# A change to a kernel

A Trainium2 kernel in raw Bass. Each change is traced through the code before it is run; then its result is given, and at the end why.

## The inputs

From the reference program:

~~~python
D_MODEL = 1024
BATCH = 1
SEQ = 256
DEPTH = 2
GRID_W = 64
MEM_LEN = 256
HEAD_DIM = 64
DA_HEADS = 4
DA_VDIM = 2 * HEAD_DIM
DA_QK = DA_HEADS * 2 * HEAD_DIM
DA_V = DA_HEADS * DA_VDIM
Q_BLOCK = 128
NA_HEADS = 8
NA_W = NA_HEADS * HEAD_DIM
NA_WIN_ROWS = 8
NA_WIN_COLS = 16
NA_QCOLS = 16
NA_KCOLS = 32
SC_W = 512
SC_K = 3
N_BRANCH = 3
BRANCH_W = 512
IN_SPLITS = (DA_QK, DA_QK, DA_V, NA_W, NA_W, NA_W, SC_W, SC_W, SC_W, N_BRANCH * D_MODEL)
IN_COLS = 7680
XA_HEADS = 4
XA_DIM = D_MODEL // XA_HEADS
D_FF = 2816
FFN_K = 3
ROPE_THETA = 10000.0
LN_EPS = 1e-5
D_MIX = D_MODEL
GLA_HEADS = 4
GLA_DK = 64
GLA_DV = 128
GLA_QK = GLA_HEADS * GLA_DK
GLA_WIDTH = GLA_HEADS * GLA_DV
GLA_LOWRANK = 16
GLA_TAU = 16.0
GLA_CHUNK = 64
SSD_HEADS = 8
SSD_HEADDIM = 64
SSD_WIDTH = SSD_HEADS * SSD_HEADDIM
SSD_GROUPS = 2
SSD_STATE = 64
SSD_BC = SSD_GROUPS * SSD_STATE
SSD_CONV = 4
SSD_CONV_DIM = SSD_WIDTH + 2 * SSD_BC
SSD_CHUNK = 128
D_FF_2 = 3584
N_EXPERTS = 8
TOP_K = 2
EPS = 1e-6
def setup_inputs(seed=0):
    out = dict(first_inputs(seed))
    for name, value in second_inputs(seed + 1).items():
        if name != "x":
            out[name + "_2"] = value
    return out
def setup_inputs(seed=0):
    import zlib
    import numpy as np
    out = dict(_drawn_inputs(seed))
    spreads = {}
    factors = {'lam_q1': 3.766,
     'lam_q2': 4.191,
     'lam_k2': 5.825,
     'subln_g': 8.0,
     'rpb': 8.0,
     'ffn_conv_b': 7.385,
     'norm1_w_2': 3.745,
     'gla_a_b_2': 5.076,
     'gla_norm_w_2': 8.0,
     'conv_b_2': 6.269,
     'ssd_norm_w_2': 26.762,
     'norm2_w_2': 3.473,
     'final_norm_w_2': 23.072,
     'd_skip_2': 30.057}
    for name, (base, spread) in spreads.items():
        noise = np.random.default_rng([zlib.crc32(name.encode()), seed]).standard_normal(out[name].shape)
        drawn = base * np.exp(spread * noise) if base else spread * noise
        out[name] = __import__('jax').numpy.asarray(drawn.astype(out[name].dtype))
    for name, factor in factors.items():
        out[name] = (out[name] * factor).astype(out[name].dtype)
    return out
~~~

## The kernel

This version passes the check below. Parts that the changes do not touch are left out, as marked.

~~~python
import math
from contextlib import ExitStack, contextmanager
import numpy as np
import concourse.bass as bass
from concourse import mybir
F32 = mybir.dt.float32
F32R = mybir.dt.float32r
ALU = mybir.AluOpType
ACT = mybir.ActivationFunctionType
AX = mybir.AxisListType
P = 128
TOK = 256
D = 1024
KD = D // P
DEPTH = 2
ALPHA = (2.0 * DEPTH) ** 0.25
SLOTS = 9
CH = 2048
# ... lines 19 to 35 left out
NARROW = 40
POOL_LOW = range(3, 14)
DT_AT = 32
class Follow:
    def __init__(self, eng, own, given=()):
        self.eng, self.own, self.last = eng, own, own
        self.here, self.followed = {s.name: 1 for s in given}, set()
    def now(self, sem):
        return self.here.get(sem.name, 0)
    def bump(self, sem, by=1):
        self.followed.add(sem.name)
        self.here[sem.name] = self.here.get(sem.name, 0) + by
    def next(self, sem, by=1):
        self.bump(sem, by)
        return self.now(sem)
    def count(self, sem):
        self.last = sem if sem is not None else self.own
        self.bump(self.last)
        return self.last
    @contextmanager
    def trip(self, per):
# ... lines 57 to 61 left out
            BAD.append((per, wrong))
        for s in set(per) - self.followed:
            self.here[s] = start.get(s, 0) + per[s]
C_ID, C_ROT, C_COS, C_SIN, C_TRI, C_BAN, C_DIAG, C_WIN, C_HALF, C_EPS1, C_EPS2, C_ONE, C_IOTA = (
    0, 128, 256, 512, 768, 896, 1024, 1152, 1216, 1218, 1219, 1220, 1221)
C_ALL = C_IOTA + P
A_LNG, A_LNB, A_SUB, A_SCW, A_FF, A_LAM0, A_LAM1, A_LAMV = 0, 24, 48, 49, 61, 149, 150, 151
A_ALL = A_LAMV + 256
B_N1, B_N2, B_ADA, B_AB, B_GN, B_CW, B_CB, B_DTB, B_ALOG, B_DS, B_SN = 0, 8, 16, 64, 66, 67, 91, 97, 105, 113, 117
B_ALL = B_SN + 4
LAYER1 = {
# ... lines 73 to 117 left out
def program(nc, io):
    w_in, w_branch, w_mix, xa_q, xa_kv, xa_o, ffn_in, ffn_out = (
        io[n] for n in ("w_in", "w_branch", "w_mix_out", "xa_q", "xa_kv", "xa_o", "ffn_w_in", "ffn_w_out"))
    with ExitStack() as ctx:
# ... lines 122 to 125 left out
        def sem(name):
            return ctx.enter_context(nc.semaphore(name))
        def tiles(ap, k):
            return ap.rearrange("p (k t) -> p k t", k=k)
# ... lines 130 to 137 left out
        merged = tiles(work[:, CH:2 * CH], KD)
        bias = work[:, 0:3072].rearrange("p (h j c) -> p h j c", h=8, j=6)
        memT = sb("memT", KD, TOK)
        kb = sb("kb", 4, TOK)
# ... lines 142 to 145 left out
        scores = sb("scores", 2, 512)
        probs = sb("probs", 2, 512)
        const = sb("const", C_ALL)
# ... lines 149 to 151 left out
        par2 = [par[:, l * B_ALL:(l + 1) * B_ALL] for l in range(DEPTH)]
# ... lines 153 to 172 left out
        with ExitStack() as loads:
            with ExitStack() as twin:
                xs = [in_scope(twin, n, KD, TOK, dt=F32R) for n in ("xs_hi", "xs_lo")]
# ... lines 176 to 185 left out
            with ExitStack() as mixer:
                qa, ka, qb, gb, gc, hc = (in_scope(mixer, n, 4, TOK) for n in ("qa", "ka", "qb", "gb", "gc", "hc"))
# ... lines 188 to 205 left out
        ident = const[:, C_ID:C_ID + P]
# ... lines 207 to 209 left out
        eps1, eps2, one = (const[:, c:c + 1] for c in (C_EPS1, C_EPS2, C_ONE))
        banks = ctx.enter_context(nc.psum_tensor("bank", [P, 8, 512], F32))
        bank = [banks[:, b, :] for b in range(8)]
        alr = scores[:, 1, 0:TOK]
# ... lines 214 to 216 left out
        ktok = [hc[:, 2 * m:2 * m + 2, :] for m in range(2)]
        att = flat[:, 4096:5120].rearrange("p (a h t) -> p a h t", a=2, h=4)
        spare = [[qhalf[a][m][:, :, :].rearrange("p k t -> p (k t)") for m in range(2)] for a in range(2)]
        states = spare[0][0][:, 0:768].rearrange("p (n j v) -> p n j v", n=3, j=2)
        cmg, btok, state = tiles(spare[0][1][:, 0:512], 2), spare[0][1][:, 512:640], spare[1][0][:, 0:512]
# ... lines 222 to 227 stand in the diff
        logit, best, placef, pair = small[:, 0:16], small[:, 16:32], small[:, 32:48], small[:, 48:56]
        htok = work[:, CH:2 * CH].rearrange("p (t d) -> p t d", t=2)
        ye = memT[:, 4:8, :].rearrange("p k t -> p (k t)")
        select, weigh = (tiles(kb[:, i, :], 2) for i in range(2))
        esilu, eact = flat[:, 0:EC], flat[:, 1024:1024 + EC]
        both = tiles(banks[:, 6:8, :].rearrange("p b c -> p (b c)")[:, 0:EC], ETILES)
        back = kb[:, 2, :]
        slots = const[:, C_IOTA:C_IOTA + P]
        w_loaded = [sem(f"w_loaded{s}") for s in range(6)]
        w_used = [sem(f"w_used{s}") for s in range(6)]
        bank_full = [sem(f"bank_full{b}") for b in range(8)]
        bank_free = [sem(f"bank_free{b}") for b in range(8)]
        tensor_step, vector_step, scalar_step, pool_step = (sem(n + "_step") for n in ("tensor", "vector", "scalar", "pool"))
        inputs_in, mem_in, par_in, bias_in, par2_in = (sem(n) for n in ("inputs_in", "mem_in", "par_in", "bias_in", "par2_in"))
# ... lines 242 to 256 left out
        mod_scaled, folded, mods_full, mods_taken = sem("mod_scaled"), sem("folded"), sem("mods_full"), sem("mods_taken")
# ... lines 258 to 260 left out
        product_ready, act_hi_ready = ([sem(f"{n}{i}") for i in range(2)] for n in ("product_ready", "act_hi_ready"))
        part_hi, part_done, gate_silu, turn_ready, turned, eact_hi_ready, eact_ready = (sem(n) for n in (
# ... lines 263 to 271 stand in the diff
            "conv_in", "conv_silu", "dt_ln", "dta_ready", "seg_ready", "seg_exp", "ssd_in", "state_in"))
        back_full, back_free, result_full, result_free, part_taken = (sem(n) for n in (
# ... lines 274 to 278 left out
        free = w_used + bank_free + [result_free, down_done]
# ... lines 280 to 339 left out
        def _(sp):
# ... lines 341 to 345 left out
            def load(pieces, s, loaded=w_loaded, apart=None):
# ... lines 347 to 352 left out
                dst = tiles(ring(s)[:, 0:k * n], k)
# ... lines 354 to 407 left out
        def _(pool):
# ... lines 409 to 419 left out
            pool.wait_ge(windows_out, 16 * DEPTH)
# ... lines 421 to 426 left out
            for l in range(DEPTH):
                with f.trip(LAYERS[l]):
# ... lines 429 to 431 left out
                    pool.dma_start(par[:, :], io["par1"][l]).then_inc(par_in, 16)
                    for side in range(2):
                        for h in range(8):
                            at = io["windows"][l, :, h, 1 - side:7 - side, 63:127]
                            src = bass.AP(at.tensor, at.offset, [[8 * 7 * 127 - 1, 64], [127, 6], [1, 64]])
                            pool.wait_ge(chunk_done, CHUNKS * l + 3 + (8 * side + h) * 10 // 16)
                            pool.dma_start(bias[64 * side:64 * side + 64, h], src).then_inc(bias_in, 16)
                    pool.wait_ge(mean_ready, f.now(mean_ready) + 2)
                    f.bump(mean_ready, 3)
# ... lines 441 to 443 left out
            f.bump(x_ready)
# ... lines 445 to 450 stand in the diff
                pool.wait_ge(chunk_hi, count + 1)
                pool.wait_ge(chunk_lo, count)
                pool.tensor_tensor(ring_low[:, at, 0:n], ring(at)[:, 0:n], high[:, 0:n].bitcast(F32), ALU.subtract).then_inc(chunk_lo, 1)
# ... lines 454 to 460 left out
            def experts():
                for e in range(EXPERTS):
                    for c, (kind, step, i) in enumerate(PARTS):
# ... lines 464 to 466 left out
                        if c % 4 == 3:
                            pool.wait_ge(part_hi, f.now(part_hi))
                            pool.tensor_tensor(ew_lo[:, h, 0:n], ring(c % 6)[:, 0:n], ew_hi[:, h, 0:n].bitcast(F32),
                                               ALU.subtract).then_inc(w_used[c % 6], 1)
# ... lines 471 to 474 left out
            for q in range(4):
                pool.wait_ge(answer_ready, q + 1)
                pool.dma_start(kpn(io["out"])[:, 2 * q:2 * q + 2, :], yT[:, 2 * q:2 * q + 2, :]).then_inc(out_done, 16)
            pool.wait_ge(out_done, 64)
        @block.tensor
        def _(pe):
            f = Follow(pe, tensor_step, free)
            spent = []
            def mm(out, lhsT, rhs, start, stop, done=None, **kw):
                ins = nc.tensor.matmul(out, lhsT, rhs, start=start, stop=stop, **kw)
                if done is not None:
                    ins.then_inc(f.count(done), 1)
                elif spent:
                    ins.then_inc(f.count(w_used[spent.pop()]), 1)
            def open_bank(b):
                pe.wait_ge(bank_free[b], f.now(bank_free[b]))
                f.bump(bank_free[b])
# ... lines 492 to 500 left out
            def three(b, i, x, k=KD, turned=False, order=None, before=None, mixer=False):
                count, at, high = mixer_place(l, i)[0:3] if mixer else (CHUNKS * l + i, SLOT_OF[i % 4], highs[i % 3])
                pe.wait_ge(chunk_lo, count + 1)
                open_bank(b)
                wh, wl = tiles(high[:, 0:k * CW], k), tiles(ring_low[:, at, 0:k * CW], k)
                order = order or [(p, t, j) for j in range(2) for t in range(k) for p in range(3)]
                released = max(n for n, (p, t, j) in enumerate(order) if p < 2)
                for n, (p, t, j) in enumerate(order):
                    if before is not None:
                        before(p, t, j)
                    w, y, cols, out = wl if p == 2 else wh, x[p == 1], slice(j * P, (j + 1) * P), bank[b][:, j * TOK:(j + 1) * TOK]
                    lhsT, rhs = (y[:, t, cols], w[:, t, :]) if turned else (w[:, t, cols], y[:, t, :])
                    if n == released:
                        nc.tensor.matmul(out, lhsT, rhs, start=False, stop=False, skip_group_check=True).then_inc(chunk_done, 1)
                    else:
                        end = n == len(order) - 1
                        mm(out, lhsT, rhs, n == 0, end, bank_full[b] if end else None, skip_group_check=True)
                spent.append(at)
# ... lines 519 to 541 left out
            def modulation(at, folds, first, full=False):
                for n in folds:
                    for j in range(2):
                        ins = nc.tensor.matmul(bank[at][:, 2 * (n - first) + j:2 * (n - first) + j + 1], fold(n)[:, j * P:(j + 1) * P], one,
# ... lines 546 to 548 left out
            def taken(b):
                pe.wait_ge(bank_free[b], f.now(bank_free[b]))
# ... lines 551 to 578 left out
            def turn_probs(u, n):
# ... lines 580 to 582 left out
                for i in range(n):
                    ins = nc.tensor.transpose(bank[b][:, i * P:(i + 1) * P], probs[:, u % 2, i * P:(i + 1) * P], ident)
# ... lines 585 to 786 left out
            for l in range(DEPTH):
                if l == 0:
                    pe.wait_ge(mods_taken, DEPTH)
                    norm_var((4, 6))
                else:
                    modulation(3, range(29, 33), 24)
                    norm_var((0, 2), (0, 8), lambda: modulation(3, range(33, 36), 24, True))
                    pe.wait_ge(mods_taken, DEPTH + 2)
                three_normed(0, 0, mixer=True)
                for b in (1, 2):
                    three(b, b, xs, mixer=True)
                narrow(3)
                three(0, 4, xs, mixer=True)
                pe.wait_ge(rows_ready, l + 1)
# ... lines 801 to 814 stand in the diff
                    mm(bank[5][:, 8 * c:8 * c + 8], tri, dta[:, c, :], True, True)
                mm(bank[5][:, 16:24], ones[:, :], dta[:, 0, :], True, True, bank_full[5])
                for q in range(4):
                    open_bank(q)
                    for i in range(4):
# ... lines 820 to 825 stand in the diff
                    open_bank(2 + t)
                    for j in range(4):
                        ins = nc.tensor.transpose(bank[2 + t][:, j * P:(j + 1) * P], qb[:, j, t * P:(t + 1) * P], ident)
                    ins.then_inc(f.count(bank_full[2 + t]), 1)
                open_bank(1)
                nc.tensor.transpose(bank[1][:, 0:P], ka[:, 0, 0:P], ident).then_inc(f.count(bank_full[1]), 1)
                pe.wait_ge(gla_in, f.next(gla_in))
                open_bank(0)
                for t in range(2):
                    for j in range(2):
                        ins = nc.tensor.transpose(bank[0][:, (2 * t + j) * P:(2 * t + j + 1) * P], ktail[:, j, t * P:(t + 1) * P], ident)
                ins.then_inc(f.count(bank_full[0]), 1)
# ... lines 838 to 843 left out
                open_bank(1)
                for c in range(2):
                    for g in range(2):
                        mm(bank[1][:, (2 * c + g) * P:(2 * c + g + 1) * P], ka[:, 0, c * P:(c + 1) * P], cmg[:, g, c * P:(c + 1) * P],
                           True, True, bank_full[1] if (c, g) == (1, 1) else None)
# ... lines 849 to 856 stand in the diff
                        for m in range(2):
                            h = 2 * j + m
# ... lines 859 to 861 left out
                open_bank(2)
                mm(bank[2][:, :], btok, xw, True, True, bank_full[2])
                three(7, 9, xs, mixer=True)
                taken(5)
# ... lines 866 to 878 left out
                for j in range(2):
                    open_bank(2 + j)
                    for i in range(2):
                        for m in range(2):
                            h = 4 * j + 2 * i + m
                            for c in range(2):
                                out = bank[2 + j][64 * m:64 * m + 64, i * TOK + c * P:i * TOK + (c + 1) * P]
                                mm(out, vb[:, c, h * 64:h * 64 + 64], seg[:, c, h, :], True, c == 0, skip_group_check=True)
# ... lines 887 to 893 stand in the diff
                           normed_sum if (h, t) == (3, 1) else None)
                pe.wait_ge(normed_sq, f.next(normed_sq))
                taken(2)
                for t in range(2):
                    for j in range(4):
                        mm(bank[2][:, t:t + 1], hc[:, j, t * P:(t + 1) * P], ones[:, 0:1], j == 0, j == 3,
# ... lines 900 to 946 left out
                else:
# ... lines 948 to 956 left out
                    for q in range(4):
                        open_bank(4 + q)
                        for i in range(4):
                            ins = nc.tensor.transpose(bank[4 + q][:, i * P:(i + 1) * P],
# ... lines 961 to 990 left out
                    def turn():
                        pe.wait_ge(turn_ready, f.next(turn_ready))
                        for j in range(ETILES):
                            ins = nc.tensor.transpose(both[:, j, :], eact[:, j * P:(j + 1) * P], ident)
# ... lines 995 to 1060 left out
        def _(dve):
# ... lines 1062 to 1064 left out
            def pairs(b):
                return tiles(bank[b][:, :], 2)
            def take(b, dst, src=None):
                dve.wait_ge(bank_full[b], f.next(bank_full[b]))
                v.tensor_copy(dst, pairs(b) if src is None else src).then_inc(f.count(bank_free[b]), 1)
# ... lines 1070 to 1158 left out
            for l in range(DEPTH):
                with f.trip(LAYERS[l]):
# ... lines 1161 to 1252 left out
                    for n in range(4):
                        for br in range(3):
# ... lines 1255 to 1259 left out
                            dst = merged[:, 2 * n:2 * n + 2, :] if br == 0 else tiles(scores[:, c % 2, :], 2)
# ... lines 1261 to 1326 left out
                    def form(p, i):
# ... lines 1328 to 1339 left out
                        for j in range(2):
                            v.scalar_tensor_tensor(conva[:, p, j, 0:TOK - 1], g[:, j, 1:TOK], ffp[:, 4 * j + 2:4 * j + 3],
                                                   conva[:, p, j, 0:TOK - 1], ALU.mult, ALU.add).then_inc(f.count(conv_ready[p] if j else vector_step), 1)
# ... lines 1343 to 1359 left out
                    if l + 1 < DEPTH:
                        normed(yT, par[:, A_LNG + 16:A_LNG + 24], par[:, A_LNB + 16:A_LNB + 24], xs, behind_inverse)
                    else:
                        normed(yT, par[:, A_LNG + 16:A_LNG + 24], covered=behind_inverse)
            def rms_gain(l, which, done=None):
                v.scalar_tensor_tensor(gain[:, :], mods[:, l, 24 * which + 8:24 * which + 16], 1.0,
                                       par2[l][:, 8 * which:8 * which + 8], ALU.add, ALU.mult).then_inc(f.count(done), 1)
            def add_gated(l, which, n, b, done):
                for i in range(2):
# ... lines 1369 to 1375 stand in the diff
            with_bias(0, 2, 0, 48)
            for l in range(DEPTH):
                p2 = par2[l]
# ... lines 1379 to 1384 left out
                    rms_gain(1, 0)
                    dve.wait_ge(f.last, f.now(f.last))
# ... lines 1387 to 1450 stand in the diff
                    else:
                        cum = cumr[:, q * 512:(q + 1) * 512]
                        take(q, cum, bank[q][:, :])
                        dve.wait_ge(f.last, f.now(f.last))
                    for i in range(4):
                        c, h = q // 2, 4 * (q % 2) + i
                        v.scalar_tensor_tensor(seg[:, c, h, :], cum[:, i * P:(i + 1) * P], cumt[:, 8 * c + h:8 * c + h + 1],
                                               const[:, C_BAN:C_BAN + P], ALU.subtract, ALU.add).then_inc(
                                                   f.count(seg_ready if (q, i) == (3, 3) else bank_free[q] if q < 2 and i == 3 else vector_step), 1)
                dve.wait_ge(cum_exp, f.next(cum_exp))
                grow2, shrink, tail = tiles(probs[:, 1, :], 2), tiles(scores[:, 0, :], 2), tiles(scores[:, 1, :], 2)
                qs = tiles(probs[:, 0, :], 2)
                v.scalar_tensor_tensor(qs, qa[:, 0:2, :], 0.125, grow2, ALU.mult, ALU.mult).then_inc(f.count(vector_step), 1)
                v.tensor_tensor(ke, qa[:, 2:4, :], shrink, ALU.mult).then_inc(f.count(vector_step), 1)
# ... lines 1465 to 1467 left out
                v.tensor_tensor(ktail, qa[:, 2:4, :], tail, ALU.mult).then_inc(f.count(gla_in), 1)
                for t in range(2):
                    dve.wait_ge(bank_full[2 + t], f.next(bank_full[2 + t]))
                    v.tensor_tensor(tiles(vb[:, t, :], 8), tiles(bank[2 + t][:, :], 8),
                                    dt[:, 8 * t:8 * t + 8].rearrange("p (h o) -> p h o", o=1).broadcast_to([P, 8, 64]), ALU.mult).then_inc(f.count(bank_free[2 + t]), 1)
                take(1, btok, bank[1][:, 0:P])
                dve.wait_ge(bank_full[0], f.next(bank_full[0]))
                for m in range(2):
                    v.tensor_scalar(ktok[m], pairs(0), half[m], None, ALU.mult).then_inc(f.count(bank_free[0] if m else vector_step), 1)
                allow = const[:, C_DIAG:C_DIAG + P].bitcast(mybir.dt.uint32)
                for a in range(2):
                    dve.wait_ge(bank_full[2 + a], f.next(bank_full[2 + a]))
                    v.copy_predicated(att[:, a, :, :], spread(allow, 4), tiles(bank[2 + a][:, :], 4)).then_inc(f.count(bank_free[2 + a]), 1)
# ... lines 1481 to 1484 left out
                for c in range(2):
                    for g in range(2):
                        s = seg[:, c, 4 * g:4 * g + 4, :]
                        v.tensor_tensor(s, s, spread(bank[1][:, (2 * c + g) * P:(2 * c + g + 1) * P], 4), ALU.mult).then_inc(f.count(bank_free[1] if (c, g) == (1, 1) else vector_step), 1)
# ... lines 1489 to 1492 left out
                for j in range(2):
                    dve.wait_ge(bank_full[4 + j], f.next(bank_full[4 + j]))
                    for n in range(3):
                        new = bank[4 + j][:, n * P:(n + 1) * P]
                        if n == 0:
                            ins = v.tensor_copy(states[:, 0, j, :], new)
                        else:
                            at = j * TOK + n * 64 + 63
                            ins = v.scalar_tensor_tensor(states[:, n, j, :], states[:, n - 1, j, :], probs[:, 1, at:at + 1], new, ALU.mult, ALU.add)
                        ins.then_inc(f.count(bank_free[4 + j] if n == 2 else vector_step), 1)
                        dve.wait_ge(f.last, f.now(f.last))
                take(2, state, bank[2][:, :])
# ... lines 1505 to 1512 stand in the diff
                        t = 2 * j + i
                        v.scalar_tensor_tensor(merged[:, 4 + t, :], qb[:, t, :], p2[:, B_DS + t:B_DS + t + 1], pairs(2 + j)[:, i, :],
                                               ALU.mult, ALU.add).then_inc(f.count(bank_free[2 + j] if i else vector_step), 1)
                dve.wait_ge(f.last, f.now(f.last))
                dve.wait_ge(gates_in, f.next(gates_in))
                v.tensor_tensor(merged[:, 4:8, :], merged[:, 4:8, :], gc[:, :, :], ALU.mult).then_inc(f.count(vector_step), 1)
                dve.wait_ge(f.last, f.now(f.last))
                v.tensor_tensor(hc[:, :, :], merged[:, 4:8, :], merged[:, 4:8, :], ALU.mult).then_inc(f.count(normed_sq), 1)
# ... lines 1521 to 1523 left out
                for j in range(2):
                    dve.wait_ge(bank_full[4 + j], f.next(bank_full[4 + j]))
                    v.scalar_tensor_tensor(merged[:, 2 * j:2 * j + 2, :], merged[:, 2 * j:2 * j + 2, :], p2[:, B_GN:B_GN + 1], pairs(4 + j),
                                           ALU.mult, ALU.mult).then_inc(f.count(bank_free[4 + j]), 1)
                dve.wait_ge(bank_full[3], f.next(bank_full[3]))
                for j in range(4):
                    ins = v.scalar_tensor_tensor(merged[:, 4 + j, :], merged[:, 4 + j, :], p2[:, B_SN + j:B_SN + j + 1], bank[3][:, 0:TOK],
                                                 ALU.mult, ALU.mult)
                ins.then_inc(f.count(merged_ready), 1)
                dve.wait_ge(f.last, f.now(f.last))
                def out_low(t):
                    dve.wait_ge(src_hi, 12 * DEPTH + 2 * l + (1 if t else 2))
                    hi, lo = (out_hi, out_lo) if t else (xs[0][:, 0:4, :], xs[1][:, 0:4, :])
                    v.tensor_tensor(lo[:, :, :], merged[:, t:t + 4, :], hi[:, :, :].bitcast(F32), ALU.subtract).then_inc(src_lo, 1)
# ... lines 1538 to 1674 left out
        def _(eng):
            f = Follow(eng, scalar_step, free)
            a = nc.scalar
            def take(b, dst, src=None):
                eng.wait_ge(bank_full[b], f.next(bank_full[b]))
                a.copy(dst, tiles(bank[b][:, :], 2) if src is None else src).then_inc(f.count(bank_free[b]), 1)
# ... lines 1681 to 1693 left out
            def mixer_high(l, i):
                count, at, high, n = mixer_place(l, i)
                loads[at] += 32 if i == 3 else 16
                eng.wait_ge(w_loaded[at], loads[at])
                if i >= 3:
                    eng.wait_ge(chunk_done, count - 2)
                elif l:
                    eng.wait_ge(*((folded, 48), (down_done, 33), (ffn_summed, 9))[i])
                else:
                    eng.wait_ge(*((folded, 24), (down_done, 20), (ffn_summed, 5))[i])
                a.copy(high[:, 0:n], ring(at)[:, 0:n]).then_inc(chunk_hi, 1)
# ... lines 1705 to 1759 left out
            def exps(u):
                b = u % 2
                eng.wait_ge(peak_ready, f.next(peak_ready))
                for m in range(2):
                    ins = a.activation(probs[:, b, m * TOK:(m + 1) * TOK], scores[:, b, m * TOK:(m + 1) * TOK], ACT.Exp,
                                       bias=peak[:, b, m:m + 1], scale=-1.0, accum_out=total[:, b, m:m + 1])
                ins.then_inc(f.count(exp_ready), 1)
            def probs_out(u, n, whole):
                b, qt = 4 + u % 2, u % 2
                dst = probsT[:, n % 2, :, :, qt * P:(qt + 1) * P]
# ... lines 1770 to 1780 left out
            for l in range(DEPTH):
                with f.trip(LAYERS[l]):
# ... lines 1783 to 1790 left out
                    for u in range(18):
                        if u < 16:
                            exps(u)
                        for k in fills(u):
                            b, i, c = 6 + k % 2, k % 2, 6 + k
                            if k < 2:
                                eng.wait_ge(bank_full[b], f.next(bank_full[b]))
                                for m in range(2):
                                    a.activation(qhalf[1][m][:, 2 * i:2 * i + 2, :], tiles(bank[b][:, :], 2), ACT.Copy,
                                                 scale=half[m]).then_inc(f.count(bank_free[b] if m else scalar_step), 1)
# ... lines 1801 to 1900 left out
            f.bump(x_ready, -1)
            for l in range(DEPTH):
                if l == 0:
                    norm(eps2, xT, x_ready, False, same=True)
# ... lines 1905 to 1920 stand in the diff
                a.activation(scores[:, 0, :], scores[:, 0, :], ACT.Exp, scale=-1.0).then_inc(f.count(scalar_step), 1)
                eng.wait_ge(f.last, f.now(f.last))
                a.activation(dtabs, dtabs, ACT.Ln, bias=one).then_inc(f.count(dt_ln), 1)
                a.activation(scores[:, 0, :], scores[:, 0, :], ACT.Ln, bias=one).then_inc(f.count(decay_ln), 1)
                a.preload_act_table(ACT.Exp)
# ... lines 1926 to 1943 stand in the diff
                a.preload_act_table(ACT.Silu)
                a.activation(gc[:, :, :], gc[:, :, :], ACT.Silu).then_inc(f.count(gates_in), 1)
                take(6, gb[:, 0:2, :])
                eng.wait_ge(f.last, f.now(f.last))
                a.activation(gb[:, 0:2, :], gb[:, 0:2, :], ACT.Silu).then_inc(f.count(gates_in), 1)
                mixer_high(l, 13)
                a.preload_act_table(ACT.Sqrt)
                eng.wait_ge(normed_sum, f.next(normed_sum))
                a.activation(std[:, 4:12], bank[4][:, 0:8], ACT.Sqrt, bias=eps2, scale=1.0 * D // P).then_inc(f.count(normed_std), 1)
                eng.wait_ge(normed_sum, f.next(normed_sum))
                a.activation(std[:, 12:14], bank[2][:, 0:2], ACT.Sqrt, bias=eps2, scale=2.0).then_inc(f.count(normed_std), 1)
                a.preload_act_table(ACT.Silu)
                eng.wait_ge(merged_ready, 2 * l + 1)
                a.copy(out_hi[:, :, :], merged[:, 4:8, :]).then_inc(src_hi, 1)
# ... lines 1958 to 1962 left out
                a.copy(xs[0][:, 0:4, :], merged[:, 0:4, :]).then_inc(src_hi, 1)
# ... lines 1964 to 2025 left out
def constants():
# ... lines 2027 to 2037 left out
    j, i = np.arange(P)[:, None], np.arange(P)[None, :]
    c[:, C_TRI:C_TRI + P] = j <= i
    c[:, C_BAN:C_BAN + P] = np.where(j <= i, 0.0, NEG)
    c[:, C_DIAG:C_DIAG + P] = (j <= i) & (j // 64 == i // 64)
    q, k = np.arange(64)[:, None], np.arange(64)[None, :]
    start = np.clip(q - 8, 0, 48)
    c[:, C_WIN:C_WIN + 64] = np.tile(np.where((k >= start) & (k < start + 16), 0.0, NEG), (2, 1))
    for m in range(2):
        c[64 * m:64 * m + 64, C_HALF + m] = 1.0
    c[:, C_EPS1], c[:, C_EPS2], c[:, C_ONE] = 1e-5, 1e-6, 1.0
    c[:, C_IOTA:C_IOTA + P] = np.arange(1, P + 1)
    return c
def columns(vector):
    v = np.asarray(vector)
    return np.moveaxis(v.reshape(-1, P), 0, 1)
def rows(vector):
    return np.broadcast_to(np.asarray(vector).reshape(1, -1), (P, np.asarray(vector).size))
BIG = ["w_in", "w_branch", "w_mix_out", "xa_q", "xa_kv", "xa_o", "ffn_w_in", "ffn_w_out", "ada_w_2", "w_in_2", "gla_a_w_2",
       "w_out_2", "ffn_w_gate_2", "ffn_w_up_2", "ffn_w_down_2", "router_w_2", "moe_w_gate_2", "moe_w_up_2", "moe_w_down_2"]
def layout(i):
# ... lines 2058 to 2063 stand in the diff
    par1 = np.zeros((DEPTH, P, A_ALL), np.float32)
    par2 = np.zeros((DEPTH, P, B_ALL), np.float32)
    for l in range(DEPTH):
        init = 0.8 - 0.6 * math.exp(-0.3 * l)
        taps = np.concatenate([np.asarray(i["ffn_conv_w"])[l], np.asarray(i["ffn_conv_b"])[l][None]], axis=0)
        par1[l, :, A_LNG:A_LNG + 24] = columns(np.asarray(i["ln_g"])[l])
        par1[l, :, A_LNB:A_LNB + 24] = columns(np.asarray(i["ln_b"])[l])
        par1[l, :, A_SUB:A_SUB + 1] = columns(np.asarray(i["subln_g"])[l])
        par1[l, :, A_SCW:A_SCW + 12] = columns(np.asarray(i["sc_conv_w"])[l])
# ... lines 2073 to 2077 left out
        for at, value in ((B_N1, columns(np.asarray(i["norm1_w_2"])[l])), (B_N2, columns(np.asarray(i["norm2_w_2"])[l])),
                          (B_ADA, columns(np.asarray(i["ada_b_2"])[l])), (B_AB, columns(np.asarray(i["gla_a_b_2"])[l])),
                          (B_GN, columns(np.asarray(i["gla_norm_w_2"])[l])), (B_CW, columns(np.asarray(i["conv_w_2"])[l])),
                          (B_CB, columns(np.asarray(i["conv_b_2"])[l])), (B_DTB, rows(np.asarray(i["dt_bias_2"])[l])),
                          (B_ALOG, rows(np.asarray(i["a_log_2"])[l])),
                          (B_DS, columns(np.repeat(np.asarray(i["d_skip_2"])[l], 64))),
# ... lines 2084 to 2090 left out
def kernel(**inputs):
# ... lines 2092 to 2094 left out
    arrays = layout(inputs)
    io = {n: nc.dram_tensor(f"in_{n}", a.shape, F32, kind="ExternalInput").ap() for n, a in arrays.items()}
    io["out"] = nc.dram_tensor("outT", (D, TOK), F32, kind="ExternalOutput").ap()
    io["windows"] = nc.dram_tensor("windows", (DEPTH, 64, 8, 7, 127), F32, kind="Internal").ap()
# ... lines 2099 to 2101 left out
~~~

## The check

Each version is built for the chip and then run in the instruction-level simulator with its race detector on. The run must end, and the outputs must be finite and agree with the reference within bounds. A version can fail by a data race, a semaphore race, a deadlock, NaN or inf, wrong values, a read of memory that it has not written, or a refusal by the build. The simulator fills memory that was never written with NaN and refuses most reads of bytes that still belong to an earlier tile. The race detector takes semaphore waits and drains, with what follows from them, as order. Queue order serves between TensorE's matmuls and transposes, except in the row-tile case below; on another engine it does not order a compute instruction's write after an earlier compute instruction's read, whatever the distance. It also counts as data races, when nothing orders them, two engines on one PSUM bank and 32-partition quadrant, reads included; two matmuls from different row tiles of one tiling mode into one bank and quadrant; and two Pool instructions in which different Q7 cores both read or both write the same 16 partitions, the cores being counted from each operand's start partition. A wait on an engine's compute instruction covers its earlier compute instructions. Most reads of SBUF or PSUM bytes last written under another tensor's name are refused, padding included.

## Change 1, to the kernel above

~~~diff
--- before.py
+++ after.py
@@ -222,6 +222,7 @@
         osq = memT[:, 4:8, :]
         cme = memT[:, 0:4, :].rearrange("p k t -> p (k t)").rearrange("p (h t) -> p h t", h=8)
         cumr, ecum = flat[:, 0:CH], flat[:, 5120:6144]
+        zt = ka[:, 2:4, :]
         seg = flat[:, CH:2 * CH].rearrange("p (c h t) -> p c h t", c=2, h=8)
         xw = kb[:, 0:2, :].rearrange("p k t -> p (k t)")
         dtraw, dtabs, dt, aexp, wtail = (small[:, c:c + n] for c, n in ((0, 16), (16, 16), (32, 16), (48, 8), (56, 8)))
@@ -263,9 +264,9 @@
             "part_hi", "part_done", "gate_silu", "turn_ready", "turned", "eact_hi_ready", "eact_ready"))
         gather_full, gather_hi, gather_free = sem("gather_full"), sem("gather_hi"), sem("gather_free")
         ffn_summed, out_done = sem("ffn_summed"), sem("out_done")
-        rows_ready, router_in = sem("rows_ready"), sem("router_in")
-        alr_ready, decay_in, decay_ln, cum_ready, cum_exp, gla_in = (sem(n) for n in (
-            "alr_ready", "decay_in", "decay_ln", "cum_ready", "cum_exp", "gla_in"))
+        rows_ready, router_in, osq_ready = sem("rows_ready"), sem("router_in"), sem("osq_ready")
+        conv_raw, decay_in, decay_ln, decay_out, cum_ready, cum_exp, gla_in = (sem(n) for n in (
+            "conv_raw", "decay_in", "decay_ln", "decay_out", "cum_ready", "cum_exp", "gla_in"))
         normed_sq, normed_sum, normed_std, normed_inv, dt_in, gates_in = (sem(n) for n in (
             "normed_sq", "normed_sum", "normed_std", "normed_inv", "dt_in", "gates_in"))
         conv_in, conv_silu, dt_ln, dta_ready, seg_ready, seg_exp, ssd_in, state_in = (sem(n) for n in (
@@ -445,6 +446,7 @@
             for l in range(DEPTH):
                 pool.dma_start(par2[l], io["par2"][l]).then_inc(par2_in, 16)
                 pool.dma_start(kb[0:16, 2 + l, :], io["gla_a_w_2"][l]).then_inc(par2_in, 16)
+                pool.dma_start(kb[16:17, 2 + l, :], io["gla_a_b_2"][l]).then_inc(par2_in, 16)
             pool.dma_start(eln[:, 0:8], io["fin"]).then_inc(par2_in, 16)
             def mixer_low(l, i):
                 count, at, high, n = mixer_place(l, i)
@@ -801,14 +803,13 @@
                 for j in range(2):
                     mm(bank[3][:, TOK + 8 * j:TOK + 8 * j + 8], alr[DT_AT:NARROW, j * P:(j + 1) * P], ident[DT_AT:NARROW, DT_AT:NARROW],
                        True, True, bank_full[3] if j else None)
-                three(1, 5, xs, mixer=True)
                 open_bank(2)
-                for j in range(2):
-                    mm(bank[2][:, j * TOK:(j + 1) * TOK], kb[0:16, 2 + l, j * P:(j + 1) * P], alr[0:16, :], True, True,
-                       bank_full[2] if j else None)
-                three(6, 6, xs, turned=True, mixer=True)
+                for t in range(2):
+                    mm(bank[2][:, t * TOK:(t + 1) * TOK], alr[0:17, t * P:(t + 1) * P], kb[0:17, 2 + l, :], True, True,
+                       bank_full[2] if t else None)
                 if l:
                     modulation(4, range(36, 48), 24, True)
+                three(1, 5, xs, mixer=True)
                 pe.wait_ge(dta_ready, f.next(dta_ready))
                 open_bank(5)
                 for c in range(2):
@@ -820,6 +821,15 @@
                         c, h = q // 2, 4 * (q % 2) + i
                         mm(bank[q][:, i * P:(i + 1) * P], dta[:, c, h:h + 1].to_broadcast([P, P]), tri, True, True,
                            bank_full[q] if i == 3 else None)
+                pe.wait_ge(decay_out, f.next(decay_out))
+                open_bank(4)
+                if l:
+                    pe.wait_ge(mods_taken, 5)
+                for j in range(2):
+                    for t in range(2):
+                        mm(bank[4][:, j * TOK + t * P:j * TOK + (t + 1) * P], zt[:, t, j * P:(j + 1) * P], const[:, C_DIAG:C_DIAG + P],
+                           True, True, bank_full[4] if j and t else None)
+                three(6, 6, xs, turned=True, mixer=True)
                 three(7, 7, xs, turned=True, mixer=True)
                 pe.wait_ge(conv_silu, f.next(conv_silu))
                 for t in range(2):
@@ -849,8 +859,6 @@
                 three(6, 8, xs, mixer=True)
                 taken(0)
                 taken(7)
-                if l:
-                    pe.wait_ge(mods_taken, 5)
                 for j in range(2):
                     open_bank(4 + j)
                     for n in range(3):
@@ -887,7 +895,7 @@
                             mm(out, state[:, h * 64:h * 64 + 64], cme[:, h, :], False, True,
                                bank_full[2 + j] if (i, m) == (1, 1) else None, skip_group_check=True)
                 three(6, 10, xs, mixer=True)
-                pe.wait_ge(normed_sq, f.next(normed_sq))
+                pe.wait_ge(osq_ready, f.next(osq_ready, 2))
                 for h in range(4):
                     for t in range(2):
                         mm(bank[4][:, 2 * h + t:2 * h + t + 1], osq[:, h, t * P:(t + 1) * P], ones[:, 0:1], True, True,
@@ -1369,7 +1377,7 @@
                     k = 2 * n + i
                     v.scalar_tensor_tensor(xT[:, k, :], pairs(b)[:, i, :], mods[:, l, 24 * which + 16 + k:24 * which + 17 + k],
                                            xT[:, k, :], ALU.mult, ALU.add).then_inc(f.count(done if i else vector_step), 1)
-            dve.wait_ge(par2_in, f.next(par2_in, 80))
+            dve.wait_ge(par2_in, f.next(par2_in, 112))
             def with_bias(l, n, at, end):
                 dve.wait_ge(mods_taken, n)
                 v.tensor_tensor(mods[:, l, at:end], mods[:, l, at:end], par2[l][:, B_ADA + at:B_ADA + end], ALU.add).then_inc(f.count(vector_step), 1)
@@ -1387,64 +1395,57 @@
                 if l == 0:
                     rms_gain(0, 0)
                 normed(xT, gain, mods[:, l, 0:8], xs, late_gain if l else None)
-                for c, dst in enumerate([hc[:, 0:2, :], hc[:, 2:4, :], kb[:, 0:2, :]]):
-                    take(c, dst)
-                dve.wait_ge(f.last, f.now(f.last))
+                v.memset(att, 0.0).then_inc(f.count(vector_step), 1)
                 raw = [hc[:, j, :] for j in range(4)] + [kb[:, j, :] for j in range(2)]
                 dst = [qb[:, j, :] for j in range(4)] + [ka[:, j, :] for j in range(2)]
-                for tap in (3, 2, 1, 0):
-                    s = 3 - tap
-                    for j in range(6):
-                        w = p2[:, B_CW + 6 * tap + j:B_CW + 6 * tap + j + 1]
-                        if s == 0:
-                            ins = v.tensor_scalar(dst[j], raw[j], w, p2[:, B_CB + j:B_CB + j + 1], ALU.mult, ALU.add)
-                        else:
-                            ins = v.scalar_tensor_tensor(dst[j][:, s:TOK], raw[j][:, 0:TOK - s], w, dst[j][:, s:TOK], ALU.mult, ALU.add)
-                    ins.then_inc(f.count(conv_in if tap == 0 else vector_step), 1)
-                    if tap == 3:
-                        dve.wait_ge(bank_full[3], f.next(bank_full[3]))
-                        v.tensor_copy(alr[0:NARROW, :], bank[3][0:NARROW, 0:TOK]).then_inc(rows_ready, 1)
-                    dve.wait_ge(f.last, f.now(f.last))
+                for c in range(3):
+                    f.bump(bank_full[c])
+                    f.bump(bank_free[c])
+                    dve.wait_ge(conv_raw, f.next(conv_raw))
+                    for tap in (2, 1, 0):
+                        back_by = 3 - tap
+                        for j in (2 * c, 2 * c + 1):
+                            w = p2[:, B_CW + 6 * tap + j:B_CW + 6 * tap + j + 1]
+                            ins = v.scalar_tensor_tensor(dst[j][:, back_by:TOK], raw[j][:, 0:TOK - back_by], w, dst[j][:, back_by:TOK],
+                                                         ALU.mult, ALU.add)
+                        ins.then_inc(f.count(conv_in if (c, tap) == (2, 0) else vector_step), 1)
+                        if tap:
+                            dve.wait_ge(f.last, f.now(f.last))
+                dve.wait_ge(bank_full[3], f.next(bank_full[3]))
+                v.tensor_scalar(alr[0:NARROW, :], bank[3][0:NARROW, 0:TOK], ident[0:NARROW, 16:17], None, ALU.add).then_inc(rows_ready, 1)
                 dve.wait_ge(bank_full[3], f.next(bank_full[3]))
                 v.tensor_tensor(tiles(dtraw, 2), tiles(bank[3][:, TOK:TOK + 16], 2), spread(p2[:, B_DTB:B_DTB + 8], 2), ALU.add).then_inc(f.count(bank_free[3]), 1)
                 dve.wait_ge(f.last, f.now(f.last))
                 v.scalar_tensor_tensor(dtabs, dtraw, -1.0, dtraw, ALU.mult, ALU.max).then_inc(f.count(dt_in), 1)
-                for c in range(2):
-                    take(c, qa[:, 2 * c:2 * c + 2, :])
-                dve.wait_ge(bank_full[2], f.next(bank_full[2]))
-                z = ka[:, 2:4, :]
+                take(2, zt)
+                dve.wait_ge(f.last, f.now(f.last))
+                v.scalar_tensor_tensor(tiles(scores[:, 0, :], 2), zt, -1.0, zt, ALU.mult, ALU.max).then_inc(f.count(decay_in), 1)
+                take(0, qa[:, 0:2, :])
                 if l:
                     mods_take(4, 1, 24, 24, 4)
                     with_bias(1, 5, 24, 48)
-                for j in range(2):
-                    v.tensor_scalar(z[:, j, :], pairs(2)[:, j, :], p2[:, B_AB + j:B_AB + j + 1], None, ALU.add).then_inc(f.count(bank_free[2] if j else vector_step), 1)
-                dve.wait_ge(f.last, f.now(f.last))
-                v.scalar_tensor_tensor(tiles(scores[:, 0, :], 2), z, -1.0, z, ALU.mult, ALU.max).then_inc(f.count(decay_in), 1)
                 dve.wait_ge(dt_ln, f.next(dt_ln))
                 v.scalar_tensor_tensor(dt, dtraw, 0.0, dtabs, ALU.max, ALU.add).then_inc(f.count(vector_step), 1)
                 dve.wait_ge(f.last, f.now(f.last))
                 v.scalar_tensor_tensor(dta[:, :, :], tiles(dt, 2), -1.0, spread(aexp, 2), ALU.mult, ALU.mult).then_inc(f.count(dta_ready), 1)
                 dve.wait_ge(decay_ln, f.next(decay_ln))
-                v.scalar_tensor_tensor(z, z, 0.0, tiles(scores[:, 0, :], 2), ALU.min, ALU.subtract).then_inc(f.count(vector_step), 1)
-                dve.wait_ge(f.last, f.now(f.last))
-                v.tensor_scalar(z, z, 1.0 / 16, None, ALU.mult).then_inc(f.count(vector_step), 1)
-                dve.wait_ge(f.last, f.now(f.last))
-                run = probs[:, 0, :].rearrange("p (n c) -> p n c", c=64)
-                zc = z.rearrange("p j (n c) -> p (j n) c", c=64)
-                for n in range(8):
-                    ins = v.tensor_tensor_scan(run[:, n, :], one.to_broadcast([P, 64]), zc[:, n, :], 0.0, ALU.mult, ALU.add)
-                ins.then_inc(f.count(vector_step), 1)
-                dve.wait_ge(f.last, f.now(f.last))
-                v.tensor_tensor(scores[:, 1, :].rearrange("p (n c) -> p n c", c=64), run[:, :, 63:64].broadcast_to([P, 8, 64]), run,
-                                ALU.subtract).then_inc(f.count(cum_ready), 1)
+                v.scalar_tensor_tensor(zt, zt, 0.0, tiles(scores[:, 0, :], 2), ALU.min, ALU.subtract).then_inc(f.count(decay_out), 1)
+                take(1, qa[:, 2:4, :])
                 dve.wait_ge(conv_silu, f.next(conv_silu))
                 for g in range(2):
                     v.tensor_scalar(cmg[:, g, :], ka[:, 1, :], half[g], None, ALU.mult).then_inc(f.count(ssd_in if g else vector_step), 1)
-                v.memset(att, 0.0).then_inc(f.count(vector_step), 1)
                 take(5, cumt[:, :], bank[5][:, 0:24])
                 dve.wait_ge(f.last, f.now(f.last))
                 v.scalar_tensor_tensor(wtail, cumt[:, 16:24], float(D), cumt[:, 0:8], ALU.mult, ALU.subtract).then_inc(f.count(vector_step), 1)
                 for q in range(4):
+                    if q == 2:
+                        run = probs[:, 0, :].rearrange("p (n c) -> p n c", c=64)
+                        dve.wait_ge(bank_full[4], f.next(bank_full[4]))
+                        f.bump(bank_free[4])
+                        v.tensor_copy(probs[:, 0, :], bank[4]).then_inc(f.count(vector_step), 1)
+                        dve.wait_ge(f.last, f.now(f.last))
+                        v.tensor_tensor(scores[:, 1, :].rearrange("p (n c) -> p n c", c=64), run[:, :, 63:64].broadcast_to([P, 8, 64]), run,
+                                        ALU.subtract).then_inc(f.count(cum_ready), 1)
                     if q < 2:
                         dve.wait_ge(bank_full[q], f.next(bank_full[q]))
                         cum = bank[q]
@@ -1505,8 +1506,6 @@
                 grown(1, pair_ready)
                 for j in range(2):
                     take(j, merged[:, 2 * j:2 * j + 2, :])
-                dve.wait_ge(f.last, f.now(f.last))
-                v.tensor_tensor(osq, merged[:, 0:4, :], merged[:, 0:4, :], ALU.mult).then_inc(f.count(normed_sq), 1)
                 for j in range(2):
                     dve.wait_ge(bank_full[2 + j], f.next(bank_full[2 + j]))
                     for i in range(2):
@@ -1905,16 +1904,29 @@
                 else:
                     norm(eps2, xT, added, True, (0, 2))
                 biased(xs[0], mods[:, l, 0:8], x_hi_ready, x_hi_ready)
-                for i in range(3, 7):
-                    mixer_high(l, i)
+                def conv_first(c):
+                    dst, raw = ((qb, hc), (qb, hc), (ka, kb))[c]
+                    at = 2 * (c % 2)
+                    eng.wait_ge(bank_full[c], f.next(bank_full[c]))
+                    a.copy(raw[:, at:at + 2, :], tiles(bank[c][:, :], 2))
+                    for i in range(2):
+                        w = B_CW + 18 + 2 * c + i
+                        ins = a.activation(dst[:, at + i, :], bank[c][:, i * TOK:(i + 1) * TOK], ACT.Identity,
+                                           bias=par2[l][:, B_CB + 2 * c + i:B_CB + 2 * c + i + 1], scale=par2[l][:, w:w + 1])
+                        ins.then_inc(conv_raw if i else bank_free[c], 1)
+                for c in range(3):
+                    if c < 2:
+                        mixer_high(l, 3 + c)
+                    conv_first(c)
+                mixer_high(l, 5)
+                mixer_high(l, 6)
+                for b, n in ((0, 3), (1, 4), (2, 7)):
+                    f.bump(bank_full[b], n)
                 eng.wait_ge(conv_in, f.next(conv_in))
                 a.activation(qb[:, :, :], qb[:, :, :], ACT.Silu).then_inc(f.count(scalar_step), 1)
                 a.activation(ka[:, 0:2, :], ka[:, 0:2, :], ACT.Silu).then_inc(f.count(conv_silu), 1)
                 a.activation(aexp, par2[l][:, B_ALOG:B_ALOG + 8], ACT.Exp).then_inc(f.count(scalar_step), 1)
                 mixer_high(l, 7)
-                for b, n in ((4, 2), (5, 3)):
-                    f.bump(bank_full[b], n)
-                    f.bump(bank_free[b], n)
                 eng.wait_ge(dt_in, f.next(dt_in))
                 a.activation(dtabs, dtabs, ACT.Exp, scale=-1.0).then_inc(f.count(scalar_step), 1)
                 eng.wait_ge(decay_in, f.next(decay_in))
@@ -1926,18 +1938,26 @@
                 mixer_high(l, 8)
                 take(6, va[:, :, 0:CW])
                 mixer_high(l, 9)
+                eng.wait_ge(bank_full[4], f.next(bank_full[4]))
+                a.activation(probs[:, 1, :], bank[4], ACT.Exp, scale=1.0 / 16).then_inc(f.count(scalar_step), 1)
+                a.activation(scores[:, 0, :], bank[4], ACT.Exp, scale=-1.0 / 16).then_inc(f.count(bank_free[4]), 1)
+                for b, n in ((4, 2), (5, 3)):
+                    f.bump(bank_full[b], n)
+                    f.bump(bank_free[b], n)
                 eng.wait_ge(cum_ready, f.next(cum_ready))
-                a.activation(probs[:, 1, :], probs[:, 0, :], ACT.Exp).then_inc(f.count(scalar_step), 1)
-                a.activation(scores[:, 0, :], probs[:, 0, :], ACT.Exp, scale=-1.0).then_inc(f.count(scalar_step), 1)
-                a.activation(scores[:, 1, :], scores[:, 1, :], ACT.Exp).then_inc(f.count(cum_exp), 1)
+                a.activation(scores[:, 1, :], scores[:, 1, :], ACT.Exp, scale=1.0 / 16).then_inc(f.count(cum_exp), 1)
                 eng.wait_ge(seg_ready, f.next(seg_ready))
                 a.activation(flat[:, CH:2 * CH], flat[:, CH:2 * CH], ACT.Exp).then_inc(f.count(scalar_step), 1)
                 a.activation(ecum, cumr[:, 1024:2048], ACT.Exp).then_inc(f.count(scalar_step), 1)
                 a.activation(wtail, wtail, ACT.Exp).then_inc(f.count(seg_exp), 1)
                 take(7, va[:, :, CW:2 * CW])
                 mixer_high(l, 10)
+                mixer_high(l, 11)
+                for j in range(2):
+                    eng.wait_ge(bank_full[j], f.next(bank_full[j]))
+                    a.activation(osq[:, 2 * j:2 * j + 2, :], tiles(bank[j][:, :], 2), ACT.Square).then_inc(osq_ready, 1)
+                    f.bump(bank_full[j])
                 take(6, gc[:, 0:2, :])
-                mixer_high(l, 11)
                 take(7, gc[:, 2:4, :])
                 mixer_high(l, 12)
                 eng.wait_ge(f.last, f.now(f.last))
@@ -2058,6 +2078,7 @@
     arrays = {n: np.ascontiguousarray(i[n]) for n in BIG}
     arrays["xT"] = np.ascontiguousarray(np.asarray(i["x"])[0].T)
     arrays["memT"] = np.ascontiguousarray(np.asarray(i["mem"])[0].T)
+    arrays["gla_a_b_2"] = np.asarray(i["gla_a_b_2"]).reshape(DEPTH, 1, -1)
     arrays["const"] = constants()
     arrays["eln"] = np.concatenate([columns(i["emb_ln_g"]), columns(i["emb_ln_b"]), columns(i["c_2"])], axis=1)
     arrays["fin"] = np.ascontiguousarray(columns(i["final_norm_w_2"]))
~~~

### Trace

1. Hunks in order.
- `zt = ka[:, 2:4, :]` is named.
- Semaphores `osq_ready`, `conv_raw` and `decay_out` are added, and `alr_ready` goes.
- Pool gains a DMA of `gla_a_b_2[l]` into `kb[16:17, 2 + l, :]`.
- TensorE: bank 2 becomes token-major with K=17, `three(1, 5)` and `three(6, 6)` move, and bank 4 gets a block-diagonal cumulative sum.
- TensorE: the `mods_taken` 5 wait moves earlier, and `osq_ready` replaces the first `normed_sq` wait.
- VectorE: the `par2_in` count goes to 112 and the first conv tap goes away. The scan becomes a copy of bank 4, and the `osq` square is removed.
- ScalarE: `conv_first` reads banks 0 to 2, two Exps read bank 4, and Square reads banks 0 and 1.
- Host: `gla_a_b_2` is reshaped to (2, 1, 256).

2. Is 112 right for `par2_in`? Each layer issues three DMAs (par2, a_w, a_b) of 16, so 96 over two layers, and `fin` adds 16. The total is 112. The wait needs every increment, so the new row has landed.

3. Is row 16 of `alr` one? `v.tensor_scalar(alr[0:NARROW, :], bank[3]..., ident[0:NARROW, 16:17], None, ALU.add)` adds 1 at partition 16 and 0 elsewhere. Rows 32 to 39 are unchanged. This needs bank 3 row 16 to hold 0, and `narrow` and its weights are left out, so that is not decided here. The K=17 operands `alr[0:17]` and `kb[0:17]` both start at partition 0. The output is tokens by 256 channels, and `take(2, zt)` stores it as [token, t, channel].

4. Does `conv_first` free a bank too early? For c=0, the i=0 activation increments `bank_free[0]`, and the i=1 activation still reads columns 256 to 511. The next opener is `three(0, 4)`. It first waits `chunk_lo` for chunk 4, which Pool gives after `chunk_hi` from `mixer_high(l, 4)`. That copy comes after `conv_first(0)` on ScalarE, and a wait on an engine's compute instruction covers its earlier compute instructions.
- For c=1, `three(1, 5)` is behind `mixer_high(l, 5)`, issued after `conv_first(1)`.
- For c=2, bank 2 reopens after `rows_ready`, which VectorE raises after its third `conv_raw` wait; the i=1 activation raises that one.
The early release is covered in all three cases.

5. Conv sums: ScalarE writes tap 3 plus bias, and VectorE waits `conv_raw`, then adds taps 2, 1, 0 with shifts 1, 2, 3. Between taps it waits `f.last`. After tap 0 of one pair the next pair touches other slices. The last tap raises `conv_in`, which ScalarE waits for before Silu. The values match the old order of taps.

6. ScalarE's counts of `bank_full`. For bank 0: raw 1, then skip 3 (qa, q=0, ktail), so the fifth is the GLA output.
- Bank 1: raw 1, then skip 4 (three 5, q=1, btok, the cmg products), so the sixth is the output.
- Bank 2: 1 plus 7.
Each trailing bump implies one later use after the mixer, in omitted lines. The printed uses fit.

7. Cycle check. `decay_out` needs `decay_ln`, which needs `decay_in` from bank 2, filled before `three(1, 5)`. The q=1 open of bank 1 needs `take(1, qa[:, 2:4, :])`, which follows `decay_out` and needs only `three(1, 5)`. Bank 0 is taken before `dt_ln`. `mixer_high(l, 8)` waits for chunks through 5, and `mixer_high(l, 9)` for chunks through 6, which TensorE runs after bank 4. Nothing printed closes a cycle.

8. Cumulative sum: `lhsT = zt[:, t, j*P...]`, rhs is `C_DIAG`, (j <= i) within blocks of 64. The output is channel by token, the inclusive sum per 64-token chunk. The factor 1/16 has moved into the Exps: scale 1/16, -1/16, and 1/16 on the difference. The arithmetic holds.

9. Who reads bank 4 after `bank_full[4]`? VectorE, at q=2: `dve.wait_ge(bank_full[4], ...)`, then `v.tensor_copy(probs[:, 0, :], bank[4])`. ScalarE: `eng.wait_ge(bank_full[4], ...)`, then `a.activation(probs[:, 1, :], bank[4], ACT.Exp, ...)` and the Exp into `scores[:, 0, :]`. Both cover all 128 partitions and the whole bank. Is one behind the other?
- ScalarE before VectorE: between TensorE's bank 4 write and its copy VectorE waits only `bank_full[5]`, `bank_full[0]`, `bank_full[1]`, `bank_full[4]` and its own steps. Those matmuls are all issued by TensorE by the end of bank 4, and none waits on ScalarE's Exps.
- VectorE before ScalarE: ScalarE's preceding waits are `take(6)` from `three(6, 6)` and `mixer_high(l, 9)`, which needs chunk 6 done. TensorE reaches chunk 6 right after bank 4, with no wait on VectorE's copy. The first wait that does depend on it is `open_bank(2)` for the transposes, later in the queue. ScalarE waits `cum_ready` only after both Exps.
So the two reads are unordered. The Trainium skill's PSUM page says two engines on one bank and quadrant collide, ScalarE read against VectorE read included, and the check counts that as a data race.

10. Is the same shape present at banks 0 and 1? ScalarE does `eng.wait_ge(bank_full[j], ...)` then Square from `bank[j]`, while VectorE does `take(j, merged[...])` on the same fill. ScalarE waits `osq_ready` nowhere and signals only TensorE. VectorE's take releases `bank_free[j]`, which ScalarE does not wait for. VectorE's printed waits before the takes include nothing raised by Square; `grown` is left out, but it stands before this and TensorE needs `osq_ready` only later. This is a second unordered pair of reads. Moreover VectorE's take alone frees bank j, so a later open could meet Square still reading; `osq_ready` before the following sums orders that.

11. Remaining: `osq_ready` gets 1+1, and the wait of `f.next(osq_ready, 2)` matches. `normed_sq` now has one increment and one wait per layer. In layer 1 the new bank 4 write waits `mods_taken` 5, raised by `with_bias` prerequisites on VectorE before `decay_out`, so it cannot block.

12. Weighing: the bank 4 pair has no order on any schedule, by the printed waits, and comes before the banks 0/1 pair. Row 16 of bank 3 stays undecided but would show only in values. The forecast is a data race, first at bank 4 between VectorE's copy and ScalarE's Exp.

Verdict before the run: it fails with a data race (chance of passing: 6 in 100).

### Result

The version failed with a data race.

~~~text
PsumBankConflict: PSUM bank conflict (core 0): Activation READ(bank) and the earlier DVE READ(bank) both use PSUM bank 4, partitions 0-31, and nothing orders them: the earlier instruction is DVE instruction #1077 and engine Activation is only synchronized with DVE instructions through #1064.
Prior Instruction I-29733 : DVE TensorCopy wait:S[bank_full4]>=25 out=[dt.float32@probs_set:[[1024, 128], [1, 512]]] in=[dt.float32@bank_set+2048:[[4096, 128], [1, 512]]]  update:S[vector_step]++1
Current Instruction I-33887 : ACT Activation wait:S[bank_full4]>=25 out=[dt.float32@probs_set+512:[[1024, 128], [1, 512]]] in=[dt.float32@bank_set+2048:[[4096, 128], [1, 512]], 0, 0.0625, 0] func=ActivationFunctionType.Exp  update:S[scalar_step]++1
~~~

## Trying a fix

Step 9 found it: the message's bank 4 pair is VectorE's `tensor_copy`, instruction #1077, and ScalarE's Exp of scale 0.0625, both on `bank_full4` 25, with VectorE known only through #1064. Step 10's pair, Square against `take(j, merged...)`, needs order too.

~~~diff
--- before.py
+++ after.py
@@ -1506,4 +1506,5 @@
                 grown(1, pair_ready)
                 for j in range(2):
+                    dve.wait_ge(osq_ready, f.next(osq_ready))
                     take(j, merged[:, 2 * j:2 * j + 2, :])
                 for j in range(2):
@@ -1940,4 +1941,5 @@
                 mixer_high(l, 9)
                 eng.wait_ge(bank_full[4], f.next(bank_full[4]))
+                eng.wait_ge(cum_ready, f.next(cum_ready))
                 a.activation(probs[:, 1, :], bank[4], ACT.Exp, scale=1.0 / 16).then_inc(f.count(scalar_step), 1)
                 a.activation(scores[:, 0, :], bank[4], ACT.Exp, scale=-1.0 / 16).then_inc(f.count(bank_free[4]), 1)
@@ -1945,5 +1947,4 @@
                     f.bump(bank_full[b], n)
                     f.bump(bank_free[b], n)
-                eng.wait_ge(cum_ready, f.next(cum_ready))
                 a.activation(scores[:, 1, :], scores[:, 1, :], ACT.Exp, scale=1.0 / 16).then_inc(f.count(cum_exp), 1)
                 eng.wait_ge(seg_ready, f.next(seg_ready))
~~~

`cum_ready` follows the VectorE copy, so both Exps, and the `bank_free[4]` they raise, now come after it. Each take waits for its Square, so `bank_free[j]` covers both readers. `cum_ready` needs neither Exp, and Square needs no take, so no printed cycle appears; `osq_ready` rises twice a layer and VectorE counts two. What remains is mostly what the first fault hid: row 16 of bank 3, the trailing `bank_full` bumps and left-out readers. Chance of passing: 77 in 100.

The patched version gave wrong values.

~~~text
output 0 (1, 256, 1024): relative error 1.279e-01 (under 2e-2 is asked for); farthest at (0, 156, 71): -29.232046127319336 for 10.270792007446289
~~~

### A second try, on top of the first

The first fault is gone: no conflict is reported, and wrong values that it hid now show. The printed conv taps, cumulative sum and scales of 1/16 recount correctly, so the likely cause is the bias row left undecided in step 3. The low-rank rows are 0 to 15 and dt starts at row `DT_AT`, 32, so rows 16 to 31 of bank 3 belong to no weight; they likely come from stale bytes between the two narrow pieces. The old K=16 product never read them. The change's `ALU.add` makes row 16 of `alr` that row plus one, so the bias is scaled differently for each token. A repair can discard row 16 before adding one. Column 15 of `C_TRI` is one through row 15 and zero below, but would also clear dt, so rows 32 to 39 are copied apart.

~~~diff
--- before.py
+++ after.py
@@ -1413,5 +1413,7 @@
                             dve.wait_ge(f.last, f.now(f.last))
                 dve.wait_ge(bank_full[3], f.next(bank_full[3]))
-                v.tensor_scalar(alr[0:NARROW, :], bank[3][0:NARROW, 0:TOK], ident[0:NARROW, 16:17], None, ALU.add).then_inc(rows_ready, 1)
+                v.tensor_scalar(alr[0:DT_AT, :], bank[3][0:DT_AT, 0:TOK], const[0:DT_AT, C_TRI + 15:C_TRI + 16], ident[0:DT_AT, 16:17],
+                                ALU.mult, ALU.add)
+                v.tensor_copy(alr[DT_AT:NARROW, :], bank[3][DT_AT:NARROW, 0:TOK]).then_inc(rows_ready, 1)
                 dve.wait_ge(bank_full[3], f.next(bank_full[3]))
                 v.tensor_tensor(tiles(dtraw, 2), tiles(bank[3][:, TOK:TOK + 16], 2), spread(p2[:, B_DTB:B_DTB + 8], 2), ALU.add).then_inc(f.count(bank_free[3]), 1)
~~~

Rows 0 to 15 are multiplied by one and gain zero; row 16 becomes zero plus one, provided bank 3 is finite there, as the finite output suggests. Rows 32 to 39 keep dt. `rows_ready` on the second instruction covers the first, so no count changes, and both write disjoint partitions from starts 0 and 32. If the left-out load already zeroes row 16, the values stay wrong; that is the main risk. Chance of passing: 77 in 100.

The patched version passed the check.

The pass bears out row 16 as the cause of the wrong values; where its bytes came from stays a guess at left-out lines. The patch cures both faults in the simulator; it was not run on a chip. It gives up the overlap of both Exps with VectorE's copy, and of each take with its Square. The Exps also wait for the subtraction, more order than the copy needs. The wait at banks 0 and 1 was not tested alone.

## Why change 1 failed

The rule is in the check's statement and the message: two engines on one bank and quadrant, reads included, need an order, and a shared `bank_full` wait gives none. The Trainium skill's PSUM page has the same hazard for the hardware. Before the change the scan ran in SBUF, and ScalarE read `probs` after `cum_ready`.

The second rule is about values: a row of ones added to K must end up as one, and adding one does that only where the row held zero. The old product took `alr[0:16, :]`, so row 16 could hold anything finite.

A chip would be harmed when the reads overlap: that page reports `PSUM_COLLISION` and mostly wrong data, ScalarE read against VectorE read included. Not run there.

The trace in hindsight. The forecast of a data race was right, and step 9 reached the very pair in the message.

Step 9 has one false phrase: VectorE "waits only `bank_full[5]`, `bank_full[0]`, `bank_full[1]`, `bank_full[4]` and its own steps". After `decay_out` it also waits on `conv_silu`, a ScalarE signal. ScalarE raises that before the Exps, so the finding stands.

Step 3 was right to leave row 16 open, and step 12 that it would show only in values: the first try met wrong values, and the patched version, which makes that row one as long as bank 3 is finite there, passed.

Step 10's pair on banks 0 and 1 is only likely, since `grown` is left out, and it was never reported, since the run stopped at bank 4. Steps 7 and 9 lean on `mixer_place`, and step 6's "one later use after the mixer" on left-out lines.

To carry over. When a change lets two engines use one PSUM bank and 32-partition quadrant after the same `bank_full` increment, look for a wait that orders the two accesses, because on trn2 even two reads there collide when they overlap. When it widens K by a row of ones, check that the row ends up as one; adding one does that only where zero was there.
